# A change to a kernel

A Trainium2 kernel in raw Bass. Each change is traced through the code before it is run; then its result is given, and at the end why.

## The inputs

From the reference program:

~~~python
D_MODEL = 1024
BATCH = 1
SEQ = 256
DEPTH = 2
DEC_BATCH = 8
DEC_SEQ = 8
PAST_LEN = 1024
PAGE_SIZE = 128
HEAD_DIM = 64
ATTN_W = D_MODEL // 2
N_Q_HEADS = ATTN_W // HEAD_DIM
N_KV_HEADS = N_Q_HEADS // 4
Q_GROUP = N_Q_HEADS // N_KV_HEADS
KV_W = N_KV_HEADS * HEAD_DIM
WINDOW = 128
BLOCK = 128
ROT_DIM = HEAD_DIM // 4
ROPE_THETA = 500000.0
SSM_W = D_MODEL - ATTN_W
SSM_GROUP_CH = 16
N_SSM_GROUPS = SSM_W // SSM_GROUP_CH
SSM_STATE = 64
DT_MIN = 1e-3
DT_MAX = 1e-1
MIX_W = ATTN_W + SSM_W
IN_W = ATTN_W + 2 * KV_W + ATTN_W + 2 * SSM_W
SPLIT_IDX = (ATTN_W, ATTN_W + KV_W, ATTN_W + 2 * KV_W, 2 * ATTN_W + 2 * KV_W,
             2 * ATTN_W + 2 * KV_W + SSM_W)
EPS = 1e-6
NEG_INF = -1e30
kernel_name = "hymba_swa_sink_s5_adaln_step"
~~~

The reference program's inputs, by name, type and shape:

~~~text
x_prompt: float32 [1, 256, 1024]
x_sample: float32 [8, 8, 1024]
cache_k: float32 [2, 8, 128, 2, 64]
cache_v: float32 [2, 8, 128, 2, 64]
state_ssm_re: float32 [2, 8, 32, 64]
state_ssm_im: float32 [2, 8, 32, 64]
c_prompt: float32 [1, 1024]
c_sample: float32 [8, 1024]
norm_g: float32 [2, 1024]
w_ada: float32 [2, 1024, 3072]
b_ada: float32 [2, 3072]
w_in: float32 [2, 1024, 2304]
attn_sinks: float32 [2, 8]
ssm_a_re: float32 [2, 32, 64]
ssm_a_im: float32 [2, 32, 64]
ssm_log_dt: float32 [2, 32]
ssm_b_re: float32 [2, 32, 64, 16]
ssm_b_im: float32 [2, 32, 64, 16]
ssm_c_re: float32 [2, 32, 16, 64]
ssm_c_im: float32 [2, 32, 16, 64]
ssm_d: float32 [2, 32, 16]
w_glu: float32 [2, 512, 512]
b_glu: float32 [2, 512]
w_out: float32 [2, 1024, 1024]
final_g: float32 [1024]
~~~

## The kernel

This version passes the check below. Parts that the changes do not touch are left out, as marked.

~~~python
from contextlib import ExitStack
import numpy as np
import concourse.bass as bass
from concourse import mybir
from concourse.alu_op_type import AluOpType as ALU
F32 = mybir.dt.float32
F32R = mybir.dt.float32r
ACT = mybir.ActivationFunctionType
AX = mybir.AxisListType
P = 128
D = 1024
KT = D // P
DEPTH = 2
SEQ = 256
NB = 8
T = 8
NS = NB * T
TOK = SEQ + NS
J = TOK // T
JP = SEQ // T
PAD = 16
NPAIR = 2 * J + PAD
HD = 64
NQ = 4
KV = 2
WIN = 128
COL_K, COL_V, COL_ZA, COL_U, COL_ZS = 512, 640, 768, 1280, 1792
NI = 16
GC = 16
NST = 64
G = 2 * NI
MT = 4
# ... lines 33 to 35 left out
CT = 1 + NB
SCALE = HD ** -0.5
ROT = HD // 4
GELU_A = 0.044715
GELU_B = 0.7978845608028654
TWO_PI = 6.283185307179586
PI_1, PI_2 = 6.28125, 0.0019350051879882812
# ... lines 43 to 50 stand in the diff
                                          4 * DEPTH * KT + 2 * DEPTH * MT, 4 * DEPTH * KT + 2 * DEPTH * MT + KT)
AC = 512
ADA_SS, ADA_GATE = (0, 2, 1, 3), (4, 5)
AROW = 32
DENSE = ([f"u{m}" for m in range(4)] + [f"q{m}" for m in range(4)] + ["k", "v"]
         + [f"za{m}" for m in range(4)] + [f"zs{m}" for m in range(4)]
# ... lines 57 to 84 left out
TURNED_AFTER = ({"u3": (0, 1, 2, 3), "q0": (4, 5), "q1": (6,), "q2": (7,)},
                {"out7": (0, 1, 2, 3), "rms": (4, 5), "u1": (6, 7)})
# ... lines 87 to 89 left out
def work_jobs():
    jobs = [(0, "cT")] + [(0, f"xT{k}") for k in range(4)] + [(0, "rowsT")] + [(0, f"xT{k}") for k in range(4, KT)]
    for l in range(DEPTH):
        ahead = l + 1 < DEPTH
# ... lines 94 to 109 stand in the diff
                                  "sc10", "sc11", "sc12", "sc13", "ss0", "ss1", "at4", "state")]
        if ahead:
            jobs.append((l + 1, "at2"))
        jobs += [(l, x) for x in ("PT0", "PT1", "PT2", "PT3", "at5", "PT4", "PT5", "PTc", "PTn", "pv0", "pv1", "pvs")]
        if ahead:
            jobs.append((l + 1, "at3"))
    return jobs + [(DEPTH, job) for job in LAST_JOBS]
def constants():
    c = np.zeros((P, C_END), np.float32)
    c[:, C_ID:C_ID + P] = np.eye(P, dtype=np.float32)
    half = ROT // 2
# ... lines 121 to 134 stand in the diff
    b4, t = r // 32, r % T
    for half_b in range(2):
        m = np.full((P, WIN + NS), NEG, np.float32)
        m[:, :WIN][np.arange(WIN)[None, :] >= t[:, None]] = 0.0
        col = np.arange(NS)
        m[:, WIN:][(col[None, :] // T == (half_b * 4 + b4)[:, None]) & (col[None, :] % T <= t[:, None])] = 0.0
        c[:, C_MS + half_b * (WIN + NS):C_MS + (half_b + 1) * (WIN + NS)] = m
    for i in range(NQ):
        c[i, C_SEL:C_SEL + P] = (r // T % NQ == i)
    return c
class Ring:
# ... lines 146 to 152 left out
    def bank(self, l, job):
        return self.banks[self._at(l, job)[0]]
    def room(self, l, job):
        b, k = self._at(l, job)
        return self._emptied[b], k
    def ready(self, l, job):
        b, k = self._at(l, job)
        return self._filled[b], k + 1
    def taken(self, l, job):
        b, k = self._at(l, job)
        return self._emptied[b], k + 1
    def filled(self, l, job):
        return self._filled[self._at(l, job)[0]]
    def emptied(self, l, job):
        return self._emptied[self._at(l, job)[0]]
class Steps:
    def __init__(self, eng, sem):
        self.eng, self.sem, self.n = eng, sem, 0
    def add(self, ins):
        self.n += 1
        ins.then_inc(self.sem, 1)
    def wait(self):
        self.eng.wait_ge(self.sem, self.n)
    def restart(self):
        if self.n:
            self.wait()
# ... lines 179 to 200 left out
def build(nc, a, out):
    ctx = ExitStack()
    with ctx:
        def sb(name, shape, dt=F32):
            return ctx.enter_context(nc.sbuf_tensor(name, shape, dt))
        def sem(name):
            return ctx.enter_context(nc.semaphore(name))
# ... lines 208 to 215 stand in the diff
        w_lo = sb("w_lo", [P, HL, D], F32R)
# ... lines 217 to 224 stand in the diff
        rstd = sb("rstd", [P, 3, 4])
        u_sb = sb("u_sb", [P, MT, T, J])
# ... lines 227 to 241 left out
        WB = R2[:, :].rearrange("p (n r i q) -> p n r i q", n=4, r=2, i=4)
        PT = R2[:, 0:3072].rearrange("p (n v q) -> p n v q", n=3, v=KV)
# ... lines 244 to 247 left out
        h0 = R3[:, 1024:1024 + 2 * P].rearrange("p (r q) -> p r q", r=2)
# ... lines 249 to 256 left out
        Bsb = sb("Bsb", [P, DEPTH, 2, NI, GC])
# ... lines 258 to 272 stand in the diff
        for n in range(1, 4):
# ... lines 274 to 280 stand in the diff
            return (ga if k < MT else gs)[:, k % MT, :]
# ... lines 282 to 288 left out
        sm = sb("sm", [P, 3, 5, 8])
# ... lines 290 to 296 stand in the diff
        Bbar = sb("Bbar", [P, 2, NI, GC])
        Asd = sb("Asd", [P, 2, NI, T + 1])
        Cdif = sb("Cdif", [P, NI, GC])
        crow = R3[0:CT, 0:D]
        cexp = R3[0:CT, D:2 * D]
# ... lines 302 to 338 left out
        rest_in, bbar_ready, sinks_turned = sem("rest_in"), sem("bbar_ready"), sem("sinks_turned")
# ... lines 340 to 344 left out
        proj = Ring(banks[0:2], [sem(f"proj_filled{b}") for b in range(2)],
                    [sem(f"proj_emptied{b}") for b in range(2)], proj_jobs())
        ada = Ring(banks[2:3], [sem("ada_filled")], [sem("ada_emptied")], ADA_JOBS)
        work = Ring(banks[3:8], [sem(f"work_filled{b}") for b in range(5)],
                    [sem(f"work_emptied{b}") for b in range(5)], work_jobs())
# ... lines 350 to 353 left out
        def scaled_at(l, k):
# ... lines 355 to 360 stand in the diff
        hblk_zero = sem("hblk_zero")
# ... lines 362 to 372 left out
        mod_ready = sem("mod_ready")
# ... lines 374 to 379 stand in the diff
        y1_ready, y_sq, y_arg, y_tanh = sem("y1_ready"), sem("y_sq"), sem("y_arg"), sem("y_tanh")
# ... lines 381 to 385 left out
        def _(sp):
# ... lines 387 to 389 left out
            def load(l, unit):
# ... lines 391 to 398 left out
                elif kind in ("q", "za"):
                    for kv in reversed(range(KV)):
                        c0 = (0 if kind == "q" else COL_ZA) + kv * NQ * HD + m * HD
                        src = a["w_in"][l, :, c0:c0 + HD].rearrange("(k p) c -> p k c", p=P)
                        sp.dma_start(tiles[:, :, kv * HD:(kv + 1) * HD], src).then_inc(landed, 16)
# ... lines 404 to 407 left out
                elif kind == "glu":
                    src = a["w_glu"][l, :, m * 2 * P:(m + 1) * 2 * P].rearrange("(k p) c -> p k c", p=P)
                    sp.dma_start(dst.rearrange("p (k c) -> p k c", k=MT), src).then_inc(landed, 16)
                else:
                    for kv in range(KV):
                        r0 = kv * NQ * HD
                        src = a["w_out"][l, r0:r0 + NQ * HD, m * P:(m + 1) * P].rearrange("(k p) c -> p k c", p=HD)
                        sp.dma_start(tiles[kv * HD:(kv + 1) * HD, 0:MT, :], src).then_inc(landed, 16)
                    src = a["w_out"][l, MT * P:, m * P:(m + 1) * P].rearrange("(k p) c -> p k c", p=P)
                    sp.dma_start(tiles[:, MT:KT, :], src).then_inc(landed, 16)
            def caches(l):
# ... lines 419 to 422 left out
                for r, name in enumerate(("state_ssm_re", "state_ssm_im")):
                    src = a[name][own].rearrange("o b (i h) p -> (o b i) (h p)", h=2)
                    sp.dma_start(h0[:, r, :], src).then_inc(h0_in, 16)
# ... lines 426 to 429 left out
            def skew(l, s):
                if s == SKEW_AT[l].count(None):
                    sp.wait_ge(zeros_set, 5)
                    sp.wait_ge(*work.taken(l, "K0"))
# ... lines 434 to 537 left out
        def _(pe):
            def mm(out_, lhsT, rhs, start, stop, free=False):
                return nc.tensor.matmul(out_, lhsT, rhs, start=start, stop=stop, skip_group_check=free)
# ... lines 541 to 562 left out
            def turn_inputs_B():
                pe.wait_ge(b_in, 16 * 2)
                for n in range(2):
                    b = proj.bank(0, f"BT{n}")
                    for c in range(8):
                        src = Braw[:, n * 8 + c:2048:GC]
# ... lines 569 to 591 left out
                    o, toks = work.bank(0, "rms")[rows, tile:tile + 1], slice(t0, t0 + rows.stop - rows.start)
# ... lines 593 to 596 left out
            def sum_squares(l, job, layers):
# ... lines 598 to 606 left out
                ins.then_inc(work.filled(l, job), 1)
            def spread_root(l):
                pe.wait_ge(rstd_done, l + 1)
                pe.wait_ge(*work.room(l, "rb"))
                for tile, rows in enumerate((P, P, NS)):
                    ins = mm(work.bank(l, "rb")[:, tile * P:tile * P + rows],
                             rstd[0:rows, 0, tile:tile + 1].to_broadcast([rows, P]), ident[0:rows, 0:rows], True, True)
                ins.then_inc(work.filled(l, "rb"), 1)
            def modulation(l, unit):
                kind, m = unit.rstrip("0123456789"), int(unit.lstrip("abcdefghijklmnopqrstuvwxyz"))
                x, n = (0 if kind == "ss" else 4) + m // 4, m % 4
                if n == 0:
                    pe.wait_ge(*ada.room(l, f"am{x}"))
                b = ada.bank(l, f"am{x}")
                src = place(l, unit)
# ... lines 622 to 627 left out
            def turn_modulation(l, x):
                pe.wait_ge(*ada.taken(l, f"am{x}"))
                pe.wait_ge(*work.room(l, f"at{x}"))
# ... lines 631 to 633 left out
                ins.then_inc(work.filled(l, f"at{x}"), 1)
            def modulations(l, unit):
                for after, own, x in QUADS[l]:
                    if after == unit:
                        for mod_unit in chunk_units(x):
                            modulation(own, mod_unit)
# ... lines 640 to 645 left out
            def project(l, job):
                o = proj.bank(l, job)[:, 0:TOK]
                pe.wait_ge(hi_done, l * len(DENSE) + DENSE.index(job) + 1)
                pe.wait_ge(*proj.room(l, job))
                for k in range(KT):
                    ins = hi_passes(o, job, k, slice(k * P, (k + 1) * P), k, k == 0)
                ins.then_inc(hi_used, 1)
                pe.wait_ge(used_of(l, job), uses_at(l, job))
                for k in range(KT):
                    ins = lo_pass(o, job, k, slice(k * P, (k + 1) * P), k, k == KT - 1)
                ins.then_inc(proj.filled(l, job), 1)
            def project_two(l, jobs, tiles, together):
                for job, k in [(job, k) for k in tiles for job in jobs] if together else \
                        [(job, k) for job in jobs for k in tiles]:
                    if k == 0:
                        pe.wait_ge(used_of(l, job), uses_at(l, job))
                        pe.wait_ge(*proj.room(l, job))
                    if together or job == jobs[0]:
# ... lines 664 to 666 left out
                    if k == KT - 1:
                        ins.then_inc(hi_used, 1)
# ... lines 669 to 681 stand in the diff
                pe.wait_ge(wb_ready, l * 8 + n + 1)
                b = work.bank(l, job)
                for i in range(4):
                    ins = nc.tensor.transpose(b[:, i * P:(i + 1) * P], WB[:, q, r, i, :], ident)
                ins.then_inc(work.filled(l, job), 1)
            def values(l):
                pe.wait_ge(*proj.taken(l, "v"))
# ... lines 689 to 695 stand in the diff
                    pe.wait_ge(*work.taken(0, "cT"))
                    for m in range(2):
# ... lines 698 to 731 left out
                for m in range(2, 4):
                    project(l, f"u{m}")
                for n in TURNED_AFTER[l].get("u3", ()):
                    turn_B(l, n)
# ... lines 736 to 743 stand in the diff
                        pe.wait_ge(h0_in, l * 32 + 32)
                        pe.wait_ge(*work.room(l, "h0"))
                        for r in range(2):
                            ins = nc.tensor.transpose(work.bank(l, "h0")[:, r * P:(r + 1) * P], h0[:, r, :], ident)
                        ins.then_inc(work.filled(l, "h0"), 1)
# ... lines 749 to 751 left out
                for n in range(8):
                    job, r, q = f"S{n}", n % 2, n // 2
                    pe.wait_ge(*work.room(l, job))
# ... lines 755 to 759 left out
                    ins.then_inc(work.filled(l, job), 1)
                pe.wait_ge(cache_in, l * 16 + 16)
                for n in range(2):
                    pe.wait_ge(*work.room(l, f"kcT{n}"))
                    for q in range(4):
                        ins = nc.tensor.transpose(work.bank(l, f"kcT{n}")[:, q * P:(q + 1) * P], kc[:, n * 4 + q, :], ident)
                    ins.then_inc(work.filled(l, f"kcT{n}"), 1)
                def kernels():
                    pe.wait_ge(g_ready, l + 1)
                    pe.wait_ge(blocks_set, 2)
                    pe.wait_ge(*work.room(l, "K0"))
                    for n in range(4):
                        for r in range(2):
                            for q in range(4):
                                i = 4 * q + n
                                ins = mm(work.bank(l, "K0")[q * 2 * GC:(q + 1) * 2 * GC, n * P:(n + 1) * P],
# ... lines 776 to 787 stand in the diff
                project(l, "za0")
                modulations(l, "za0")
# ... lines 790 to 809 stand in the diff
                    for q in range(4):
                        i = 4 * n + q
                        for r in range(2):
                            at = 1280 + (r * NI + i) * 2 * J
                            mm(work.bank(l, f"y{n}")[:, q * NPAIR:(q + 1) * NPAIR],
                               Gm[:, r, i, 1:T + 1].rearrange("p t c -> p (t c)"), R1[:, at:at + NPAIR],
                               r == 0 and q == 0, False, True)
                def local(n):
# ... lines 818 to 825 left out
                    ins.then_inc(work.filled(l, f"y{n}"), 1)
# ... lines 827 to 836 left out
                for kv in range(KV):
                    rows = slice(kv * HD, (kv + 1) * HD)
                    for n in range(2):
# ... lines 840 to 846 stand in the diff
                    rows = slice(kv * HD, (kv + 1) * HD)
                    job = f"ss{kv}"
                    pe.wait_ge(*work.room(l, job))
                    pe.wait_ge(*work.taken(l, "kcT0"))
# ... lines 851 to 861 stand in the diff
                pe.wait_ge(*work.room(l, "state"))
                pe.wait_ge(fin_ready, l + 1)
                b = work.bank(l, "state")
                for r in range(2):
                    nc.tensor.transpose(b[:, r * P:(r + 1) * P],
                                        fin[:, r, 1:1 + NB, :].rearrange("p b i -> p (b i)"), ident)
                for r in range(2):
                    ins = nc.tensor.transpose(b[0:NI, (2 + r) * P:(3 + r) * P], fin[:, r, 0, :], ident)
                ins.then_inc(work.filled(l, "state"), 1)
                pe.wait_ge(*work.taken(l, "vT"))
# ... lines 872 to 876 left out
                def turn_probabilities(tiles):
                    for n in tiles:
                        pe.wait_ge(p_ready, l * 3 + (1 if n < 2 else 2))
                        job, kv = f"PT{n}", n % 2
                        pe.wait_ge(*work.room(l, job))
                        for i in range(NQ):
                            src = P0[:, kv, i, :] if n < 2 else P1[:, kv, i, (n // 2 - 1) * P:(n // 2) * P]
                            ins = nc.tensor.transpose(work.bank(l, job)[:, i * P:(i + 1) * P], src, ident)
                        ins.then_inc(work.filled(l, job), 1)
                turn_probabilities(range(4))
                for m in range(4):
# ... lines 888 to 890 left out
                    pe.wait_ge(*proj.room(l, f"glu{m}"))
# ... lines 892 to 902 left out
                    ins.then_inc(proj.filled(l, f"glu{m}"), 1)
# ... lines 904 to 906 left out
                pe.wait_ge(*work.room(l, "PTc"))
                pe.wait_ge(*work.room(l, "PTn"))
# ... lines 909 to 912 left out
                ins.then_inc(work.filled(l, "PTc"), 1)
# ... lines 914 to 917 left out
                ins.then_inc(work.filled(l, "PTn"), 1)
                for job, parts in (("pv0", ((0, 0),)), ("pv1", ((1, 0), (2, 1)))):
                    pe.wait_ge(*work.room(l, job))
                    for n, _ in parts:
                        for kv in range(KV):
                            pe.wait_ge(*work.taken(l, f"PT{2 * n + kv}"))
# ... lines 924 to 927 left out
                    ins.then_inc(work.filled(l, job), 1)
                pe.wait_ge(*work.room(l, "pvs"))
# ... lines 930 to 986 left out
        def _(act):
# ... lines 988 to 998 left out
            def inputs_B():
                for n in range(2):
                    act.wait_ge(*proj.ready(0, f"BT{n}"))
                    src = proj.bank(0, f"BT{n}")[:, :].rearrange("p (c w) -> p w c", c=8)
# ... lines 1003 to 1009 left out
            def inputs_C():
                for n in range(4):
                    l, r = n // 2, n % 2
                    act.wait_ge(*work.ready(0, f"CT{n}"))
                    for h in range(2):
                        rows = slice(h * NST, (h + 1) * NST)
                        src = work.bank(0, f"CT{n}")[rows, :].rearrange("p (i h c) -> p i h c", h=2, c=GC)[:, :, h, :]
# ... lines 1017 to 1031 left out
            def hi_part(l, n):
                unit = DENSE[n]
                act.wait_ge(loaded_of(l, unit), loads_at(l, unit))
                if n >= HL or l:
                    act.wait_ge(hi_used, l * len(DENSE) + n - HL + 1)
                fn(w_hi[:, n % HL, :], place(l, unit), ACT.Copy).then_inc(hi_done, 1)
# ... lines 1038 to 1041 left out
            def modulation_rows(l, x):
                unit = f"ss{4 * x + 3}" if x < 4 else f"gate{4 * x - 13}"
                act.wait_ge(used_of(l, unit), uses_at(l, unit))
                n = AM_JOBS.index((l, f"am{x}"))
                if n:
                    before, job = AM_JOBS[n - 1]
                    act.wait_ge(*work.ready(before, f"at{job[2:]}"))
                fn(arow_of(l, x), ada.bank(l, f"am{x}")[:, :], ACT.Copy).then_inc(ada.emptied(l, f"am{x}"), 1)
# ... lines 1050 to 1052 left out
            for l in range(DEPTH):
                step.restart()
                def turned_B(n):
                    act.wait_ge(*work.ready(l, f"WB{n}"))
                    src = work.bank(l, f"WB{n}")[:, :].rearrange("p (i q) -> p i q", i=4)
                    fn(WB[:, n // 2, n % 2], src, ACT.Copy)\
                        .then_inc(work.emptied(l, f"WB{n}"), 1)
# ... lines 1060 to 1071 left out
                for k in range(KT):
                    if l == 0 and k in (2, 4):
                        modulation_rows(0, 2 if k == 2 else 3)
                    if k % 4 == 0:
                        act.wait_ge(ts_done, l * 2 + k // 4 + 1)
                        fn(h_hi[:, k:k + 4, SEQ:TOK], (ga, gs)[k // 4][:, :, SEQ:TOK], ACT.Copy).then_inc(hhs_done, 1)
                    act.wait_ge(mod_ready, (2 if k < 4 else 4) if l == 0 else l * 6 + 4)
                    act.wait_ge(*scaled_at(l, k))
                    fn(h_hi[:, k, 0:SEQ], xn(k)[:, 0:SEQ], ACT.Identity, bias=mod[:, k, 0:1]).then_inc(hhi_done, 1)
                for m in range(4):
                    act.wait_ge(*proj.ready(l, f"u{m}"))
                    fn(u_sb[:, m], proj.bank(l, f"u{m}")[:, 0:TOK].rearrange("p (j t) -> p t j", t=T), ACT.Copy)\
                        .then_inc(proj.emptied(l, f"u{m}"), 1)
# ... lines 1085 to 1088 left out
                    if (l, m) == (0, 1):
# ... lines 1090 to 1092 left out
                        for h in range(2):
                            rows = slice(h * NST, (h + 1) * NST)
                            fn(Bblk[rows, :, :, h, :], Bbar[rows], ACT.Copy).then_inc(blocks_set, 1)
                    for n in TURNED_AFTER[l].get(f"u{m}", ()):
# ... lines 1097 to 1105 stand in the diff
                    raw_rows(m, f"q{m}")
                    hi_part(l, 6 + m)
# ... lines 1108 to 1114 left out
                for n in range(8):
                    job, r, q = f"S{n}", n % 2, n // 2
                    act.wait_ge(*work.ready(l, job))
                    for h in range(2):
                        rows = slice(h * NST, (h + 1) * NST)
                        src = work.bank(l, job)[rows, 0:4 * NPAIR].rearrange(
                            "p (i x) -> p i x", i=4)[:, :, h * J:(h + 1) * J]
                        ins = fn(Ssb[rows, r, 4 * q:4 * q + 4, :], src, ACT.Copy)
                        if h == 1:
                            ins.then_inc(work.emptied(l, job), 1)
                        else:
                            step.add(ins)
                for n in range(2):
                    act.wait_ge(*work.ready(l, f"kcT{n}"))
                    fn(kcT[:, 4 * n:4 * n + 4, :], work.bank(l, f"kcT{n}")[:, :].rearrange("p (b w) -> p b w", b=4),
                       ACT.Copy).then_inc(work.emptied(l, f"kcT{n}"), 1)
                def kernel_rows():
                        act.wait_ge(*work.ready(l, "K0"))
                        for q in range(4):
                            ins = fn(Ksb[0:2 * GC, 4 * q:4 * q + 4, :],
                                     work.bank(l, "K0")[q * 2 * GC:(q + 1) * 2 * GC, :].rearrange("p (n x) -> p n x", n=4),
                                     ACT.Copy)
                            if q == 3:
                                ins.then_inc(work.emptied(l, "K0"), 1)
                            else:
                                step.add(ins)
# ... lines 1141 to 1146 stand in the diff
                hi_part(l, 11)
                act.wait_ge(*work.ready(l, "vT"))
                step.add(fn(vtok[:, 0:2, :], work.bank(l, "vT")[:, 0:2 * P].rearrange("p (n q) -> p n q", n=2), ACT.Copy))
                fn(vtok[0:NS, 2, :], work.bank(l, "vT")[0:NS, 2 * P:3 * P], ACT.Copy).then_inc(work.emptied(l, "vT"), 1)
                def gate(n, job):
                    act.wait_ge(*proj.ready(l, job))
                    if n >= 2:
                        before = f"za{n - 2}" if n - 2 < 4 else f"zs{n - 6}"
                        act.wait_ge(*proj.taken(l, before))
                    fn(ez[:, n % 2, :], proj.bank(l, job)[:, 0:TOK], ACT.Tanh, scale=0.5).then_inc(gate_tanh, 1)
# ... lines 1157 to 1159 left out
                for m in range(2):
                    gate(m, f"za{m}")
                    if m == 0 and l + 1 < DEPTH:
                        modulation_rows(l + 1, 1)
                    hi_part(l, 12 + m)
                    if m == 0:
                        act.wait_ge(zeros_set, 5)
                        act.wait_ge(*work.taken(l, "K0"))
                        for s in range(SKEW_AT[l].count(None)):
# ... lines 1169 to 1174 stand in the diff
                step.wait()
                act.wait_ge(*work.taken(l, "ktok"))
                for prompt, sample, src, new in ((out[2], out[6], ktok, 1), (out[3], out[7], vtok, 2)):
                    act.dma_start(prompt[own].rearrange("o b w v d -> (o b w) (v d)"), src[:, new - 1, :])\
# ... lines 1179 to 1189 stand in the diff
                    for v in heads:
                        for i in range(n):
# ... lines 1192 to 1194 left out
                    if KV - 1 in heads:
                        fn(sm[:, g, 3, 0:KV * n], sm[:, g, 3, 0:KV * n], ACT.Exp).then_inc(p_exp, 1)
                act.wait_ge(fin_ready, l + 1)
                for h in range(2):
                    for n in (2 * h, 2 * h + 1):
                        act.wait_ge(*work.ready(l, f"y{n}"))
                        src = work.bank(l, f"y{n}")[:, 0:4 * NPAIR].rearrange("p (q x) -> p q x", q=4)[:, :, 0:2 * J]
                        fn(Ysb[:, 8 * n:8 * n + 8, :].rearrange("p (q h) j -> p q (h j)", h=2), src, ACT.Copy)\
                            .then_inc(work.emptied(l, f"y{n}"), 1)
# ... lines 1204 to 1216 left out
                def gelu_hi(m):
                    act.wait_ge(yg_ready, l * MT + m + 1)
                    fn(h_hi[:, MT + m, :], yg[:, m, :], ACT.Copy, scale=0.5).then_inc(yghi, 1)
                def turned_probabilities(n):
                    act.wait_ge(*work.ready(l, f"PT{n}"))
                    fn(PT[:, n // 2, n % 2, :], work.bank(l, f"PT{n}")[:, :], ACT.Copy)\
                        .then_inc(work.emptied(l, f"PT{n}"), 1)
# ... lines 1224 to 1227 left out
                fn(stage[0:NI, 2:4, :], work.bank(l, "state")[0:NI, 2 * P:4 * P].rearrange("p (r q) -> p r q", r=2),
                   ACT.Copy).then_inc(work.emptied(l, "state"), 1)
# ... lines 1230 to 1319 left out
        def _(dve):
# ... lines 1321 to 1324 left out
            def own(ins):
                step.add(ins)
                step.wait()
# ... lines 1328 to 1413 left out
            def samples(ap):
                return ap[..., SEQ:TOK].rearrange("p (b t) -> p b t", b=NB)
# ... lines 1416 to 1422 left out
            def modulation_of(l, x):
# ... lines 1424 to 1426 left out
                src = work.bank(l, f"at{x}")[:, :].rearrange("p (q j c) -> p q c j", j=4, c=AROW)[:, :, 0:CT, :]
# ... lines 1428 to 1549 left out
            for l in range(DEPTH):
                step.restart()
                cur = small[:, l, :]
                rb = work.bank(l, "rb")
# ... lines 1554 to 1564 left out
                def sample_lo(half):
                    dve.wait_ge(hhs_done, l * 2 + half + 1)
# ... lines 1567 to 1576 left out
                dve.wait_ge(*work.ready(l, "rb"))
                if l == 0:
# ... lines 1579 to 1585 left out
                    step.wait()
# ... lines 1587 to 1619 left out
                if l == 0:
# ... lines 1621 to 1627 left out
                    cp(small[:, :, S_SINKS:S_SINKS + KV],
                       ada.bank(0, "sinks")[:, 0:DEPTH * KV].rearrange("p (l s) -> p l s", l=DEPTH))\
                        .then_inc(ada.emptied(0, "sinks"), 1)
                    outputs_summed()
                    carriers(0, 0)
                    dve.wait_ge(rest_in, 16)
                else:
                    for m in range(4):
# ... lines 1636 to 1655 stand in the diff
                        lo_part(l, 7 + m)
                    else:
# ... lines 1658 to 1664 stand in the diff
                if l + 1 < DEPTH:
# ... lines 1666 to 1672 stand in the diff
                else:
                    carriers(l, 3)
                step.add(v.memset(Hst[:, :, :, 0:1], 0.0))
                dve.wait_ge(*work.taken(l, "h0"))
                dve.wait_ge(*work.taken(l, "S7"))
                step.wait()
# ... lines 1679 to 1683 left out
                half = [P, 2, NI, JP // 2]
# ... lines 1685 to 1690 left out
                def silu(n, job, dst):
                    dve.wait_ge(gate_tanh, l * 8 + n + 1)
                    stt(dst, ez[:, n % 2, :], 1.0, proj.bank(l, job)[:, 0:TOK], ALU.add, ALU.mult).then_inc(proj.emptied(l, job), 1)
# ... lines 1694 to 1702 left out
                own(tt(four, four, wide[:, :, :, 1::2], ALU.add))
# ... lines 1704 to 1710 stand in the diff
                    last = k == JP // 4 - 1
                    step.add(tt(rec[:, 0], H, a32, ALU.mult))
                    step.add(tt(rec[:, 1], Hst[:, ::-1, :, 4 * k], a32i, ALU.mult))
                    step.wait()
                    own(tt(rec[:, 0], rec[:, 0], four[:, :, :, k], ALU.add))
# ... lines 1716 to 1722 stand in the diff
                        lo_part(l, 12 + n)
                        if n == 1 and l + 1 < DEPTH:
# ... lines 1725 to 1747 left out
                def masked(job, g, v, first, heads, masks):
# ... lines 1749 to 1751 left out
                    for i in range(heads):
# ... lines 1753 to 1757 left out
                        if i == heads - 1:
                            ins.then_inc(work.emptied(l, job), 1)
                        else:
                            step.add(ins)
                def maximum(g):
# ... lines 1763 to 1765 left out
                    step.wait()
# ... lines 1767 to 1890 left out
            for n in (1, 3, 5):
                half, tile, rows = n // 3, n % 3, P if n % 3 < 2 else NS
# ... lines 1893 to 1900 left out
            def own(ins):
                step.add(ins)
                step.wait()
# ... lines 1904 to 1994 left out
~~~

## The check

Each version is built for the chip and then run in the instruction-level simulator with its race detector on. The run must end, and the outputs must be finite and agree with the reference within bounds. A version can fail by a data race, a semaphore race, a deadlock, NaN or inf, wrong values, a read of memory that it has not written, or a refusal by the build. The simulator fills memory that was never written with NaN and refuses most reads of bytes that still belong to an earlier tile.

## Change 1, to the kernel above

~~~diff
--- before.py
+++ after.py
@@ -43,8 +43,9 @@
 PI_3 = TWO_PI - PI_1 - PI_2
 PI_SAFE = 3.1415925
 ROUND = 12582912.0
-C_ID, C_ROT, C_COS, C_SIN = 0, 128, 256, 576
-C_MP, C_MS, C_SEL, C_END = 896, 1152, 1536, 1664
+ROW = 400
+C_ID, C_COS, C_SIN = 0, 128, 128 + ROW
+C_MP, C_MS, C_SEL, C_END = 928, 1184, 1568, 1696
 S_G, S_BADA, S_BGLU, S_D, S_SINKP, S_SINKS = 0, 8, 32, 36, 40, 48
 S_A8R, S_A8I, S_A16R, S_A16I, S_A32R, S_A32I, S_END = 50, 66, 98, 114, 146, 162, 194
 R_G, R_BADA, R_BGLU, R_D, R_FIN, R_END = (0, DEPTH * KT, 4 * DEPTH * KT, 4 * DEPTH * KT + DEPTH * MT,
@@ -94,16 +95,13 @@
         if l == 0:
             jobs += [(l, "rms"), (l, "rb")]
             jobs += [(0, f"at{x}") for x in range(4)] + [(0, f"CT{n}") for n in range(4)]
-            jobs += [(l, x) for x in ("WB0", "WB1", "WB2", "WB3", "WB4", "WB5", "rope0", "WB6", "rope1", "WB7", "h0",
-                                      "rope2")]
+            jobs += [(l, x) for x in ("WB0", "WB1", "WB2", "WB3", "WB4", "WB5", "WB6", "WB7", "h0")]
         else:
-            jobs += [(l, x) for x in ("WB0", "WB1", "WB2", "WB3", "rms", "WB4", "WB5", "rb", "WB6", "WB7", "rope0",
-                                      "rope1", "h0", "rope2")]
+            jobs += [(l, x) for x in ("WB0", "WB1", "WB2", "WB3", "rms", "WB4", "WB5", "rb", "WB6", "WB7", "h0")]
         if ahead:
             jobs.append((l + 1, "at0"))
         jobs += [(l, f"S{n}") for n in range(8)]
-        jobs += [(l, x) for x in (("kcT0", "kcT1", "rope3", "rope4", "vT", "K0") if l == 0 else
-                                  ("kcT0", "kcT1", "rope3", "K0", "rope4", "vT"))]
+        jobs += [(l, x) for x in (("kcT0", "kcT1", "vT", "K0") if l == 0 else ("kcT0", "kcT1", "K0", "vT"))]
         if ahead:
             jobs.append((l + 1, "at1"))
         jobs += [(l, x) for x in ("ktok", "sc00", "sc01", *[f"y{n}" for n in range(4)],
@@ -121,14 +119,11 @@
     inv = (np.float32(500000.0) ** (-np.arange(half, dtype=np.float32) / np.float32(half))).astype(np.float32)
     pos = np.concatenate([np.arange(SEQ), np.tile(PAST + np.arange(T), NB)]).astype(np.float32)
     ang = pos[None, :] * inv[:, None]
-    c[:, C_COS:C_COS + TOK] = 1.0
-    for kv in range(KV):
-        a = kv * HD
-        for d in range(half):
-            c[a + d, C_COS:C_COS + TOK] = c[a + d + half, C_COS:C_COS + TOK] = np.cos(ang[d])
-            c[a + d, C_SIN:C_SIN + TOK] = -np.sin(ang[d])
-            c[a + d + half, C_SIN:C_SIN + TOK] = np.sin(ang[d])
-            c[a + d + half, C_ROT + a + d] = c[a + d, C_ROT + a + d + half] = 1.0
+    for p in range(P):
+        h, d, piece = p // 32 % 2, p // 4 % half, p % 4
+        tok = (piece * ROW + np.arange(ROW)) % TOK
+        c[p, C_COS:C_COS + ROW] = np.cos(ang[d, tok])
+        c[p, C_SIN:C_SIN + ROW] = np.sin(ang[d, tok]) * (1.0 if h else -1.0)
     r = np.arange(P)
     diff = P + r[:, None] - np.arange(2 * P)[None, :]
     c[:, C_MP:C_MP + 2 * P] = np.where((diff >= 0) & (diff <= WIN), 0.0, NEG)
@@ -208,8 +203,7 @@
         banks = [ctx.enter_context(nc.psum_tensor(f"bank{b}", [P, 512], F32)) for b in range(8)]
         const = sb("const", [P, C_SEL])
         ident = const[:, C_ID:C_ID + P]
-        rot = const[:, C_ROT:C_ROT + P]
-        cos, sin = const[:, C_COS:C_COS + TOK], const[:, C_SIN:C_SIN + TOK]
+        cos, sin = const[:, C_COS:C_COS + ROW], const[:, C_SIN:C_SIN + ROW]
         mean = sb("mean", [P, P])
         raw = sb("raw", [P, RAW, D])
         w_hi = sb("w_hi", [P, HL, D], F32R)
@@ -217,8 +211,8 @@
         xT = sb("xT", [P, KT, TOK])
         h_hi = sb("h_hi", [P, KT, TOK], F32R)
         h_lo = sb("h_lo", [P, KT, TOK], F32R)
-        hn = sb("hn", [P, 2, TOK])
-        hf = sb("hf", [P, 2, TOK])
+        hh = sb("hh", [P, 4 * TOK])
+        hn = hh[:, 0:2 * TOK].rearrange("p (n t) -> p n t", n=2)
         ez = sb("ez", [P, 2, TOK])
         sq = ez
         sqsum = sb("sqsum", [P, TOK])
@@ -258,15 +252,15 @@
         Csb = sb("Csb", [P, DEPTH, 2, NI, GC])
         Bblk = sb("Bblk", [P, 2, NI, 2, GC])
         pt = sb("pt", [P, 2, 4 * GC * T])
-        qT = sb("qT", [P, NQ, SEQ])
-        qs = sb("qs", [P, NB, NQ, T])
-        kT = sb("kT", [P, TOK])
-        qraw, rt = hn, hf
+        qk = sb("qk", [P, NQ + 1, TOK])
+        kT = qk[:, NQ, :]
+        vraw = hn[:, 0, :]
+        pairs = hh[:, TOK:TOK + 2 * ROW].rearrange("p (n x) -> p n x", n=2)
         vtok = sb("vtok", [P, 3, P])
         ktok = R3[:, 2048:2048 + 2 * P].rearrange("p (n q) -> p n q", n=2)
         kcT = sb("kcT", [P, NB, WIN])
         vc = U[:, :, :].rearrange("p g j -> p (g j)")[:, 0:NB * P].rearrange("p (b q) -> p b q", b=NB)
-        spare = [qT[:, :, :].rearrange("p i n -> p (i n)"), kcT[:, :, :].rearrange("p b n -> p (b n)"),
+        spare = [qk[:, :, :].rearrange("p i n -> p (i n)")[:, 0:D], kcT[:, :, :].rearrange("p b n -> p (b n)"),
                  R3[:, 0:D], R3[:, D:2 * D]]
         spare += [Toep[:, 0:8, :].rearrange("p g q -> p (g q)"), R1[:, 2560:2560 + D],
                   pt[:, :, :].rearrange("p n x -> p (n x)"), scan[:, :, :].rearrange("p n x -> p (n x)")]
@@ -274,7 +268,7 @@
             spare.append(Gm[:, :, :, :, :].rearrange("p r i t c -> p (r i t c)")[:, n * D:(n + 1) * D])
         spare += [R2[:, 3 * D:4 * D], Upad[:, 0:D], u_sb[:, :, :, :].rearrange("p m t j -> p (m t j)")[:, 0:D]]
         fin = sb("fin", [P, 2, 1 + NB, NI])
-        stage = hn[:, :, :].rearrange("p a b -> p (a b)")[:, 0:4 * P].rearrange("p (n q) -> p n q", n=4)
+        stage = hh[:, 0:4 * P].rearrange("p (n q) -> p n q", n=4)
         ga = sb("ga", [P, MT, TOK])
         gs = sb("gs", [P, MT, TOK])
         def xn(k):
@@ -290,7 +284,7 @@
         rec = sb("rec", [P, 2, 2, NI])
         def arow_of(l, x):
             return R3[:, 2048:2048 + AC] if l == 0 and x < 4 or l == 1 and x < 2 else \
-                hn[:, :, :].rearrange("p a b -> p (a b)")[:, 0:AC]
+                hh[:, 0:AC]
         wide = scan[:, 0, :].rearrange("p (r i k) -> p r i k", r=2, i=NI)
         prod = scan[:, 1, :].rearrange("p (r i k) -> p r i k", r=2, i=NI)
         ge = scan[:, :, 0:TOK]
@@ -355,6 +349,11 @@
             return (tp_done, l * (KT - 1) + k + 1) if k < KT - 1 else work.taken(l, "rb")
         def h_at(l, k):
             return h_ready, l * (KT + 2) + k + 2 + k // 4
+        def rope_rows(v, d, n):
+            return qk[v * HD + d:v * HD + d + n, :, :].rearrange("p i n -> p (i n)").rearrange("p (c x) -> p c x", x=ROW)
+        def pair_rows(n, v, d, count):
+            p = v * 64 + 4 * d
+            return pairs[p:p + 4 * count, n, :].rearrange("(p c) x -> p c x", c=4)
         def output_ring(n):
             return proj if f"yT{n}" in LAST_PROJ_JOBS else work
         dve_step, act_step, pool_step = sem("dve_step"), sem("act_step"), sem("pool_step")
@@ -374,6 +373,7 @@
         mean_set = sem("mean_set")
         wb_ready, g_ready, zeros_set = sem("wb_ready"), sem("g_ready"), sem("zeros_set")
         H_ready, fin_ready = sem("H_ready"), sem("fin_ready")
+        rope_in, rope_done, rope_back = sem("rope_in"), sem("rope_done"), sem("rope_back")
         gate_tanh = sem("gate_tanh")
         max_ready, p_exp, p_ready = sem("max_ready"), sem("p_exp"), sem("p_ready")
         mixhi, mix_ready = sem("mixhi"), sem("mix_ready")
@@ -669,13 +669,6 @@
                     ins = lo_pass(o, job, k, cols, k, k == KT - 1)
                     if k == KT - 1:
                         ins.then_inc(proj.filled(l, job), 1)
-            def rope(l, n):
-                job = f"rope{n}"
-                if (l, n) == (0, 0):
-                    pe.wait_ge(rest_in, 16)
-                pe.wait_ge(*work.room(l, job))
-                pe.wait_ge(*proj.taken(l, f"q{n}" if n < 4 else "k"))
-                mm(work.bank(l, job)[:, 0:TOK], rot, qraw[:, n % 2, :], True, True).then_inc(work.filled(l, job), 1)
             def turn_B(l, n):
                 job, r, q = f"WB{n}", n % 2, n // 2
                 pe.wait_ge(*work.room(l, job))
@@ -689,7 +682,7 @@
                 pe.wait_ge(*work.room(l, "vT"))
                 b = work.bank(l, "vT")
                 for n, rows in enumerate((P, P, NS)):
-                    ins = nc.tensor.transpose(b[0:rows, n * P:(n + 1) * P], qraw[:, 1, n * P:n * P + rows], ident)
+                    ins = nc.tensor.transpose(b[0:rows, n * P:(n + 1) * P], vraw[:, n * P:n * P + rows], ident)
                 ins.then_inc(work.filled(l, "vT"), 1)
             for l in range(DEPTH):
                 if l == 0:
@@ -736,8 +729,6 @@
                 for m in range(4):
                     project(l, f"q{m}")
                     modulations(l, f"q{m}")
-                    if m:
-                        rope(l, m - 1)
                     for n in TURNED_AFTER[l].get(f"q{m}", ()):
                         turn_B(l, n)
                     if m == 2:
@@ -776,12 +767,10 @@
                                          Bblk[:, r, i].rearrange("p h c -> p (h c)"),
                                          Gm[:, r, i, 0:T].rearrange("p t c -> p (t c)"), r == 0, r == 1, True)
                     ins.then_inc(work.filled(l, "K0"), 1)
-                rope(l, 3)
                 project(l, "k")
                 if l:
                     kernels()
                 project(l, "v")
-                rope(l, 4)
                 values(l)
                 if l == 0:
                     kernels()
@@ -790,20 +779,20 @@
                 project(l, "za1")
                 if l + 1 < DEPTH:
                     turn_modulation(l + 1, 1)
+                for m in range(2, 4):
+                    project(l, f"za{m}")
+                    modulations(l, f"za{m}")
                 pe.wait_ge(*work.room(l, "ktok"))
-                pe.wait_ge(*work.taken(l, "rope4"))
+                pe.wait_ge(rope_back, (l + 1) * 32)
                 b = work.bank(l, "ktok")
                 nc.tensor.transpose(b[:, 0:P], kT[:, P:2 * P], ident)
                 nc.tensor.transpose(b[0:NS, P:2 * P], kT[:, SEQ:TOK], ident).then_inc(work.filled(l, "ktok"), 1)
-                for m in range(2, 4):
-                    project(l, f"za{m}")
-                    modulations(l, f"za{m}")
                 for kv in range(KV):
                     rows = slice(kv * HD, (kv + 1) * HD)
                     job = f"sc0{kv}"
                     pe.wait_ge(*work.room(l, job))
                     for i in range(NQ):
-                        ins = mm(work.bank(l, job)[:, i * P:(i + 1) * P], qT[rows, i, 0:P], kT[rows, 0:P], True, True)
+                        ins = mm(work.bank(l, job)[:, i * P:(i + 1) * P], qk[rows, i, 0:P], kT[rows, 0:P], True, True)
                     ins.then_inc(work.filled(l, job), 1)
                 def carried(n):
                     pe.wait_ge(*work.room(l, f"y{n}"))
@@ -840,7 +829,7 @@
                         job = f"sc1{2 * kv + n}"
                         pe.wait_ge(*work.room(l, job))
                         for q in range(2):
-                            ins = mm(work.bank(l, job)[:, q * 2 * P:(q + 1) * 2 * P], qT[rows, 2 * n + q, P:SEQ],
+                            ins = mm(work.bank(l, job)[:, q * 2 * P:(q + 1) * 2 * P], qk[rows, 2 * n + q, P:SEQ],
                                      kT[rows, 0:SEQ], True, True)
                         ins.then_inc(work.filled(l, job), 1)
                 for kv in range(KV):
@@ -851,11 +840,11 @@
                     pe.wait_ge(*work.taken(l, "kcT1"))
                     for hb in range(2):
                         o = work.bank(l, job)[:, hb * (WIN + NS):(hb + 1) * (WIN + NS)]
-                        mm(o[:, WIN:], qs[rows, hb * 4:hb * 4 + 4].rearrange("p b i t -> p (b i t)"),
+                        mm(o[:, WIN:], qk[rows, 0:NQ, SEQ + 32 * hb:SEQ + 32 * (hb + 1)].rearrange("p i (b t) -> p b i t", b=4),
                            kT[rows, SEQ:TOK], True, True, True)
                         for q in range(4):
                             ins = mm(o[q * 32:(q + 1) * 32, 0:WIN],
-                                     qs[rows, hb * 4 + q].rearrange("p i t -> p (i t)"),
+                                     qk[rows, 0:NQ, SEQ + 32 * hb + T * q:SEQ + 32 * hb + T * (q + 1)],
                                      kcT[rows, hb * 4 + q, :], True, True, True)
                     ins.then_inc(work.filled(l, job), 1)
                 turn_modulation(l, 4)
@@ -1097,9 +1086,7 @@
                         turned_B(n)
                 def raw_rows(n, job):
                     act.wait_ge(*proj.ready(l, job))
-                    if n >= 2:
-                        act.wait_ge(*work.taken(l, f"rope{n - 2}"))
-                    fn(qraw[:, n % 2, :], proj.bank(l, job)[:, 0:TOK], ACT.Copy).then_inc(proj.emptied(l, job), 1)
+                    fn(vraw if job == "v" else qk[:, n, :], proj.bank(l, job)[:, 0:TOK], ACT.Copy).then_inc(proj.emptied(l, job), 1)
                 for m in range(4):
                     if m == 3 and l + 1 < DEPTH:
                         modulation_rows(l + 1, 0)
@@ -1141,6 +1128,13 @@
                         step.wait()
                 raw_rows(4, "k")
                 hi_part(l, 10)
+                for m in range(4):
+                    act.wait_ge(*proj.taken(l, f"q{m}"))
+                act.wait_ge(*proj.taken(l, "k"))
+                for v in range(KV):
+                    act.dma_start(pair_rows(0, v, 0, 16), rope_rows(v, 0, 16)).then_inc(rope_in, 16)
+                    for h in range(2):
+                        act.dma_start(pair_rows(1, v, 8 * h, 8), rope_rows(v, 8 - 8 * h, 8)).then_inc(rope_in, 16)
                 if l:
                     kernel_rows()
                 raw_rows(5, "v")
@@ -1169,6 +1163,14 @@
                             for h in range(2):
                                 act.dma_start(Toep[s * GC:(s + 1) * GC, h::2, s * GC:P],
                                               Ksb[h * GC:(h + 1) * GC, :, 0:P - s * GC]).then_inc(skew_in, 16)
+                act.wait_ge(rope_done, l + 1)
+                for v in range(KV):
+                    act.dma_start(rope_rows(v, 0, 16), pair_rows(0, v, 0, 16)).then_inc(rope_back, 16)
+                for m in range(2, 4):
+                    gate(m, f"za{m}")
+                    hi_part(l, 12 + m)
+                    if m == 3:
+                        modulation_rows(l, 4)
                 act.wait_ge(*work.ready(l, "ktok"))
                 step.add(fn(ktok[:, 0, :], work.bank(l, "ktok")[:, 0:P], ACT.Copy))
                 fn(ktok[0:NS, 1, :], work.bank(l, "ktok")[0:NS, P:2 * P], ACT.Copy).then_inc(work.emptied(l, "ktok"), 1)
@@ -1179,11 +1181,6 @@
                         .then_inc(kv_stored, 16)
                     act.dma_start(sample[own, :, WIN - T:WIN].rearrange("o b t v d -> (o b) t (v d)"),
                                   src[0:NS, new, :]).then_inc(kv_stored, 16)
-                for m in range(2, 4):
-                    gate(m, f"za{m}")
-                    hi_part(l, 12 + m)
-                    if m == 3:
-                        modulation_rows(l, 4)
                 def exponentials(g, heads=range(KV)):
                     buf, n = ((P0, NQ), (P1, NQ), (Ps, 2))[g]
                     act.wait_ge(max_ready, l * 3 + g + 1)
@@ -1636,20 +1633,11 @@
                         lo_part(l, m + 2)
                         if m % 2:
                             carriers(l, m // 2)
-                def rope(n):
-                    job = f"rope{n}"
-                    if n:
-                        dve.wait_ge(*work.taken(l, f"rope{n - 1}"))
-                    dve.wait_ge(*proj.taken(l, f"q{n}" if n < 4 else "k"))
-                    step.add(tt(rt[:, 0, :], qraw[:, n % 2, :], cos, ALU.mult))
-                    dve.wait_ge(*work.ready(l, job))
-                    own(tt(rt[:, 1, :], work.bank(l, job)[:, 0:TOK], sin, ALU.mult))
-                    if n < 4:
-                        step.add(tt(qT[:, n, :], rt[:, 0, 0:SEQ], rt[:, 1, 0:SEQ], ALU.add))
-                        tt(qs[:, :, n, :], samples(rt[:, 0, :]), samples(rt[:, 1, :]), ALU.add)\
-                            .then_inc(work.emptied(l, job), 1)
-                    else:
-                        tt(kT[:, :], rt[:, 0, :], rt[:, 1, :], ALU.add).then_inc(work.emptied(l, job), 1)
+                def rope():
+                    dve.wait_ge(rope_in, (l + 1) * 96)
+                    step.add(tt(pairs[:, 0, :], pairs[:, 0, :], cos, ALU.mult))
+                    own(tt(pairs[:, 1, :], pairs[:, 1, :], sin, ALU.mult))
+                    tt(pairs[:, 0, :], pairs[:, 0, :], pairs[:, 1, :], ALU.add).then_inc(rope_done, 1)
                 lo_part(l, 6)
                 for m in range(3):
                     if m < 2:
@@ -1658,7 +1646,6 @@
                         dve.wait_ge(*work.ready(l, "h0"))
                         cp(Hst[:, :, :, JP:J], work.bank(l, "h0")[:, 0:2 * P].rearrange(
                             "p (r b i) -> p r i b", r=2, b=NB)).then_inc(work.emptied(l, "h0"), 1)
-                    rope(m)
                     if l and m == 0:
                         carriers(l, 2)
                 lo_part(l, 9)
@@ -1666,7 +1653,6 @@
                     modulation_of(l + 1, 0)
                 if l == 0:
                     carriers(0, 1)
-                    rope(3)
                     carriers(0, 2)
                     carriers(0, 3)
                     lo_part(l, 10)
@@ -1704,7 +1690,6 @@
                 own(tt(four, four, cross, ALU.add))
                 own(cp(Hst[:, :, :, 4], four[:, :, :, 0]))
                 if l:
-                    rope(3)
                     lo_part(l, 10)
                 for k in range(1, JP // 4):
                     H = Hst[:, :, :, 4 * k]
@@ -1716,7 +1701,8 @@
                     own(tt(fin[:, :, 0, :] if last else Hst[:, :, :, 4 * k + 4], rec[:, 0], rec[:, 1], ALU.add))
                     if k == 1:
                         lo_part(l, 11)
-                        rope(4)
+                    if k == 4:
+                        rope()
                     if k in GATES_AT:
                         n = GATES_AT.index(k)
                         silu(n, f"za{n}", ga[:, n, :])
~~~

### Trace

1. Hunks in order.
- Constants: `C_ROT` goes, `ROW = 400` arrives, and cos/sin become 400 wide.
- `work_jobs`: all `rope*` jobs leave the five-bank work ring.
- `constants()`: cos/sin are filled for all 128 partitions.
- `build`: `rot` goes. `hn` and `hf` become `hh` [P, 1280], with `hn` = columns 0:640.
- `qT`, `qs`, `kT` become `qk` [P, 5, 320]; `vraw` and `pairs` are views of `hh`; `spare[0]` is in `qk`.
- `stage` and `arow_of` now name `hh[:, 0:512]`.
- Helpers `rope_rows`, `pair_rows`; semaphores `rope_in`, `rope_done`, `rope_back`.
- PE: `rope` removed, `ktok` moved behind za2/za3 with a `rope_back` wait, score operands from `qk`.
- ACT: `raw_rows` writes `qk` or `vraw`; six DMAs in, two back; gates za2/za3 and `modulation_rows(l, 4)` move ahead of the `ktok` wait.
- DVE: five ropes become one `rope()` at k == 4.

2. Offsets. `C_COS` 128, `C_SIN` 528, `C_MP` 928, `C_MS` 928 + 256 = 1184, `C_SEL` 1184 + 2 × 192 = 1568, `C_END` 1696. `const` grows by 32 floats, 128 bytes a partition. `qk` holds 1600 floats, against 1024 + 256 + 320 = 1600 before. `hh` holds 1280, as `hn` and `hf` did. Space does not decide anything.

3. Is the rotation the same? For partition v·64 + 4d + c, `piece = p % 4` is c and `d = p // 4 % half` is d mod 8. Flat elements c·400 to c·400 + 399 of a `qk` row have token (c·400 + x) % 320, which is what `tok` holds. For d < 8, h = 0 and sin is negated; the partner comes from `rope_rows(v, 8, 8)`. For d = 8..15 the partner is `rope_rows(v, 0, 8)` with plus sin. Dims 16 to 63 are untouched, as cos = 1 and sin = 0 made them before. The arithmetic agrees.

4. Semaphore counts. Per layer ACT issues 2 × (1 + 2) = 6 DMAs into `rope_in`: 96, and DVE waits for `(l + 1) * 96`, so 96 then 192. `rope_back` gets 2 × 16 = 32, and PE waits for 32 then 64. `rope_done` gets 1 per layer. Layer 1's DMAs are issued after layer 0's full counts were consumed. The counts close.

5. `qk` accesses. ACT waits on `proj.taken` of q0 to q3 and k before the incoming DMAs, so its own Copies have landed. DVE waits for the full 96. The last `tt` increments `rope_done` and ACT waits for it before the DMAs back, so the `qk` reads precede the `qk` writes. PE waits for `rope_back` before `ktok`, `sc00` and every later score. The new stationary view `p i (b t) -> p b i t` gives 4 × 4 × 8 = 128 columns in the old b, i, t order; the slice `[rows, 0:NQ, 8 columns]` gives 32. Both stay inside `rows`.

6. Does DVE reach k == 4? `JP // 4` is 8, so k runs 1..7. ACT issues the incoming DMAs after `hi_part(l, 10)`, with no wait on `rope_done` before them. ACT's gates 2 and 3 now follow `act.wait_ge(rope_done, l + 1)`, so DVE must not meet `silu(2)` before k == 4. `GATES_AT` is left out; since `rope()` stands before the gate test, a value of 4 or more for n = 2 is safe. The printed lines do not settle it.

7. The view in `pair_rows`: `(p c) x -> p c x` on SBUF gives dim 0 a step of four rows and dim 1 a step of one row, that is, whole partitions in a non-leading dim. The Trainium skill's DMA page warns that such an SBUF-side pattern builds and runs but mis-addresses on the chip, since the partition comes from dim 0 alone. The check runs in the simulator, and the skill does not say which reading it follows. This is a real fault risk whose effect under the check stays open.

8. `hh` columns. `vraw` is 0:320, `pairs[:, 0]` is 320:720, `pairs[:, 1]` is 720:1120. `vraw` and `pairs` are disjoint, so `raw_rows(5, "v")` may run beside the incoming DMAs. `stage` and `arow_of` are 0:512, overlapping `vraw` and columns 320:512 of `pairs[:, 0]`. Which writes into 0:512 come near the rope?

9. `modulation_rows(l, 4)` uses `arow_of(l, 4)`. For l = 0, x < 4 is false; for l = 1, x < 2 is false; both give `hh[:, 0:AC]`, 512 columns on all 128 partitions. The write is `fn(arow_of(l, x), ada.bank(...)[:, :], ACT.Copy)`.
New ACT order: wait `rope_done`; two `act.dma_start(rope_rows(v, 0, 16), pair_rows(0, v, 0, 16))`, reading `hh` columns 320:720; gate 2 and `hi_part(l, 14)`; gate 3, `hi_part(l, 15)`; `modulation_rows(l, 4)`; only then `act.wait_ge(*work.ready(l, "ktok"))`.
Issuing a DMA on ACT's queue does not complete it. Does anything between hold ACT until `rope_back` reaches 32?

10. Waits in between. `gate` waits on `proj.ready` of za2/za3 and `proj.taken` of za0/za1. PE projects za2 and za3 before `pe.wait_ge(rope_back, (l + 1) * 32)`, and DVE's `silu` does not wait on `rope_back`. `hi_part` waits on loads and on `hi_used` from earlier projections. `modulation_rows` waits for the use of `gate3` and for `at` of the previous ada job, which for l = 0 should be layer 1's at1, turned right after za1.

11. Only the use of `gate3` could carry the order, if PE did that matmul after `ktok`. `QUADS` is left out, but printed lines narrow it. PE calls `modulations(l, f"za{m}")` for m = 2 and 3, both before the `rope_back` wait. The ada ring has one bank, and `work_jobs` orders at1 of layer l + 1, then at4 of layer l, then at2. So the first chunk after za0's belongs to am4, and a chunk placed at za2 or za3 is that one. ACT's place for it, after gate za3, fits. Nothing then links ACT's write to the DMA's completion.

12. Before the change, `modulation_rows(l, 4)` came after the `ktok` wait and no DMA of the rotation read the buffer. Now an in-flight read of `hh[:, 320:512]` and an ACT write of the same bytes are unordered; if the write wins, rotated q values in columns 0 to 191 of each piece are replaced by modulation rows.

13. Remaining places. `vraw` against the same write: ACT waits on `work.ready(l, "vT")` first, so PE's transposes have finished. `stage` is written after `state`, which PE issues past its `rope_back` wait, so that overlap closes. Reuse of `spare[0]` is now met earlier, by ACT's `raw_rows` for q0 in place of DVE; the unit staged there is left out. DVE's cos/sin reads follow `dve.wait_ge(rest_in, 16)`.

14. Weighing. The counts, the rotation and the score operands should hold. The first fault is expected in layer 0: `modulation_rows(0, 4)` overwriting `hh[:, 0:512]` while the `rope_back` DMAs may still read columns 320:512, on any schedule in which gate3 is consumed before `ktok`, as the PE order indicates. Behind it rank the partition-stepping DMA view, which would give wrong values if the simulator addresses as the chip does, and the unseen `GATES_AT`. The forecast is a data race.

Verdict before the run: it fails with a data race (chance of passing: 22 in 100).

### Result

The version was refused by the build.

~~~text
AssertionError: matmul: the stationary operand (lhsT) lowers to [[1600, 64], [8, 4], [320, 4], [1, 8]], which must be a [K, M] pattern with exactly one free dimension (got 4 dims including the partition dim); slice or rearrange lhsT so its free dims merge (the compiler back end: "RHS AP can only have one free dimension")
  line 1978, in kernel: build(nc, a, out)
  line 537, in build: @block.tensor
  line 843, in _: mm(o[:, WIN:], qk[rows, 0:NQ, SEQ + 32 * hb:SEQ + 32 * (hb + 1)].rearrange("p i (b t) -> p b i t", b=4),
  line 540, in mm: return nc.tensor.matmul(out_, lhsT, rhs, start=start, stop=stop, skip_group_check=free)
~~~

## Trying a fix

The build rejects the `lhsT` of line 843. Its list [[1600, 64], [8, 4], [320, 4], [1, 8]] is 64 partitions of `qk`, then b, i and t. The i step is a whole token row, 320, so b, i and t cannot merge into the one free dimension that a stationary operand may have. The change deleted `qs`, where the steps were 32, 8 and 1 and merged. Step 5 counted columns and order only. The second matmul has the same slip: i at 320 and t at 1 leave two free dimensions. The queries are the output rows, so they must stay stationary. A repair must gather the 256 rotated sample values into a b, i, t block after `rope_back`. ACT can do that before `modulation_rows(l, 4)`; its `rope_back` wait also closes the race of steps 9 to 12.

~~~diff
--- before.py
+++ after.py
@@ -256,4 +256,5 @@
         kT = qk[:, NQ, :]
         vraw = hn[:, 0, :]
+        qs = hh[:, D:4 * TOK].rearrange("p (b i t) -> p b i t", b=NB, i=NQ)
         pairs = hh[:, TOK:TOK + 2 * ROW].rearrange("p (n x) -> p n x", n=2)
         vtok = sb("vtok", [P, 3, P])
@@ -375,4 +376,5 @@
         H_ready, fin_ready = sem("H_ready"), sem("fin_ready")
         rope_in, rope_done, rope_back = sem("rope_in"), sem("rope_done"), sem("rope_back")
+        qs_ready = sem("qs_ready")
         gate_tanh = sem("gate_tanh")
         max_ready, p_exp, p_ready = sem("max_ready"), sem("p_exp"), sem("p_ready")
@@ -839,11 +841,12 @@
                     pe.wait_ge(*work.taken(l, "kcT0"))
                     pe.wait_ge(*work.taken(l, "kcT1"))
+                    pe.wait_ge(qs_ready, l + 1)
                     for hb in range(2):
                         o = work.bank(l, job)[:, hb * (WIN + NS):(hb + 1) * (WIN + NS)]
-                        mm(o[:, WIN:], qk[rows, 0:NQ, SEQ + 32 * hb:SEQ + 32 * (hb + 1)].rearrange("p i (b t) -> p b i t", b=4),
+                        mm(o[:, WIN:], qs[rows, hb * 4:hb * 4 + 4].rearrange("p b i t -> p (b i t)"),
                            kT[rows, SEQ:TOK], True, True, True)
                         for q in range(4):
                             ins = mm(o[q * 32:(q + 1) * 32, 0:WIN],
-                                     qk[rows, 0:NQ, SEQ + 32 * hb + T * q:SEQ + 32 * hb + T * (q + 1)],
+                                     qs[rows, hb * 4 + q].rearrange("p i t -> p (i t)"),
                                      kcT[rows, hb * 4 + q, :], True, True, True)
                     ins.then_inc(work.filled(l, job), 1)
@@ -1171,4 +1174,7 @@
                     hi_part(l, 12 + m)
                     if m == 3:
+                        act.wait_ge(rope_back, (l + 1) * 32)
+                        fn(qs[:, :, :, :], qk[:, 0:NQ, SEQ:TOK].rearrange("p i (b t) -> p b i t", b=NB),
+                           ACT.Copy).then_inc(qs_ready, 1)
                         modulation_rows(l, 4)
                 act.wait_ge(*work.ready(l, "ktok"))
~~~

Both stationary operands merge again, to 128 and 32 columns. `qs` takes columns 1024 to 1279 of `hh`, so no space is added; its overlap with `pairs[:, 1]` is dead after `rope_done`, and `stage` and `arow_of` end at 512. One semaphore is new, counting 1 then 2. ACT's new wait depends only on DMAs already issued. The partition-stepping `pair_rows` view, the left-out `GATES_AT` and the reuse of `spare[0]` remain as hidden risks, so passing is only somewhat likely. Chance of passing: 60 in 100.

The patched version was refused by the build.

~~~text
AssertionError: Cannot rearrange SBTensorHandle or PSumTensorHandle across different partitions
  line 1984, in kernel: build(nc, a, out)
  line 978, in build: @block.scalar
  line 1138, in _: act.dma_start(pair_rows(0, v, 0, 16), rope_rows(v, 0, 16)).then_inc(rope_in, 16)
  line 357, in pair_rows: return pairs[p:p + 4 * count, n, :].rearrange("(p c) x -> p c x", c=4)
~~~

### A second try, on top of the first

The first fault is gone: the tensor block is built, and the build now stops in the scalar block, at a refusal that the first one hid. `pair_rows` rearranges an SBUF slice with `(p c) x -> p c x`. That splits the partition dimension in two, the view which step 7 took to build. Here it is refused outright. No such split is needed: `pairs[p:p + 4 * count, n, :]` is 64 or 32 partitions of 400, and partition 4d + c comes in the same row-major order as piece c of row d in `rope_rows`, 16 or 8 rows by 4 by 400. The kernel's `sample` store already pairs an 8 by 8 by 128 destination with a 64 by 128 source. A repair has to leave the partitions in dim 0; mending the helper serves all eight DMAs.

~~~diff
--- before.py
+++ after.py
@@ -355,5 +355,5 @@
         def pair_rows(n, v, d, count):
             p = v * 64 + 4 * d
-            return pairs[p:p + 4 * count, n, :].rearrange("(p c) x -> p c x", c=4)
+            return pairs[p:p + 4 * count, n, :]
         def output_ring(n):
             return proj if f"yT{n}" in LAST_PROJ_JOBS else work
~~~

The slice steps one partition in dim 0, and each side of a DMA still holds 25600 or 12800 elements in the same order, so the values and the counts 96 and 32 stand. `rope_rows` splits only the free dimension. The risk is a DMA refusing a [16, 4, 400] side against [64, 400], though the `sample` store has that form. `GATES_AT`, the reuse of `spare[0]` and the copy into `qs` have not been run yet and weigh more. Chance of passing: 64 in 100.

The patched version passed the check.

The run confirms that the two patches together cure both refusals; the patched version was not run on a chip. The wait before `modulation_rows(l, 4)` was not tested alone, so the race of steps 9 to 12 stays unproven. The first try's "A repair must gather" is too strong: samples written in b, i, t order before the rotation would also do, if the cos and sin tables were laid out to match. The cost is a copy, a semaphore and ACT's earlier wait; the compact rotation stays.

## Why change 1 failed

The rule that decides the first refusal comes from its message: a stationary operand has exactly one free dimension. Before the change, the separate `qs` of [P, NB, NQ, T] kept both sample operands contiguous.

The second refusal has its own rule, as its message puts it: an `SBTensorHandle` or `PSumTensorHandle` cannot be rearranged across different partitions. The Trainium skill's SBUF page also takes an operand's partitions from dim 0 alone, for the compute engines, and its DMA page warns of the same form in a DMA.

On a chip. The build refuses this version, so no program exists and nothing reaches a chip.

The trace in hindsight. Step 5 went wrong. It said the new stationary view "gives 4 × 4 × 8 = 128 columns in the old b, i, t order" and passed over the strides; step 14 repeated that the score operands should hold. A count of columns was taken as legality, though the lost flattening was visible in the diff.

Step 7 was right to distrust the view in `pair_rows`, but took it to build and left only its addressing open. The build refuses it.

Step 14 and the verdict forecast a data race as the first fault and left a refusal by the build out of their list. The race of step 12 was never reached: the failing version was not built, and the patched version makes ACT wait for `rope_back` before it writes `arow_of(l, 4)`. Step 12 is also slightly wrong about what that write could replace: piece 3 starts at flat element 1200, so its columns 80 to 191 hold rotated k values, not q values. The left-out `GATES_AT` and the reuse of `spare[0]` did not make the patched version fail.

To carry over. When a matmul's stationary operand is re-sliced out of a differently laid out buffer, write its [step, count] list and check that the free dims merge into one; the right number of columns is not enough. Check as well that every rearrange of an SBUF view leaves its partition dimension alone.
